# A change to a kernel

A Trainium2 kernel in Tile. Each change is traced through the code before it is run; then its result is given, and at the end why.

## The inputs

From the reference program:

~~~python
D_MODEL = 1024
BATCH = 1
SEQ = 512
DEPTH = 2
GRID_W = 64
ROPE_THETA = 10000.0
Q_BLOCK = 128
EPS = 1e-6
N_MIXERS = 2
N_MEM = 256
MEM_HEADS = 4
MEM_HEAD_DIM = 128
MEM_W = MEM_HEADS * MEM_HEAD_DIM
MLA_HEADS = 8
MLA_Q_RANK = 384
MLA_KV_RANK = 256
MLA_NOPE = 128
MLA_ROPE = 64
MLA_V = 128
MLA_IN_W = MLA_Q_RANK + MLA_KV_RANK + MLA_ROPE
GQA_HEADS = 8
GQA_KV_HEADS = 2
GQA_HEAD_DIM = 128
GQA_Q_W = GQA_HEADS * GQA_HEAD_DIM
GQA_KV_W = GQA_KV_HEADS * GQA_HEAD_DIM
GQA_IN_W = GQA_Q_W + 2 * GQA_KV_W
MIX_W = MLA_HEADS * MLA_V + MEM_W
D_FF = -(-8 * D_MODEL // (3 * 256)) * 256
kernel_name = "hybrid_mla_gqa_memory_encoder"
_drawn_inputs = setup_inputs
def setup_inputs(seed: int = 0) -> dict:
    key = jax.random.key(seed)
    ks = iter(jax.random.split(key, 32))
    n_mla = (DEPTH + 1) // 2
    n_gqa = DEPTH // 2
    def w(shape, fan_in):
        return jax.random.normal(next(ks), shape, jnp.float32) * (fan_in ** -0.5)
    def gain(shape):
        return 1.0 + 0.05 * jax.random.normal(next(ks), shape, jnp.float32)
    return {
        "x": jax.random.normal(next(ks), (BATCH, SEQ, D_MODEL), jnp.float32),
        "mem": jax.random.normal(next(ks), (BATCH, N_MEM, D_MODEL), jnp.float32),
        "mem_norm": gain((D_MODEL,)),
        "norm_mix": gain((DEPTH, D_MODEL)),
        "norm_ffn": gain((DEPTH, D_MODEL)),
        "w_out": w((DEPTH, MIX_W, D_MODEL), MIX_W),
        "w_mem_kv": w((DEPTH, D_MODEL, 2 * MEM_W), D_MODEL),
        "memq_norm": gain((DEPTH, MEM_HEAD_DIM)),
        "memk_norm": gain((DEPTH, MEM_HEAD_DIM)),
        "w_gate_up": w((DEPTH, D_MODEL, 2 * D_FF), D_MODEL),
        "w_down": w((DEPTH, D_FF, D_MODEL), D_FF),
        "mla_w_in": w((n_mla, D_MODEL, MLA_IN_W + MEM_W), D_MODEL),
        "mla_q_a_norm": gain((n_mla, MLA_Q_RANK)),
        "mla_w_q_b": w((n_mla, MLA_Q_RANK, MLA_HEADS * (MLA_NOPE + MLA_ROPE)), MLA_Q_RANK),
        "mla_kv_a_norm": gain((n_mla, MLA_KV_RANK)),
        "mla_w_kv_b": w((n_mla, MLA_KV_RANK, MLA_HEADS * (MLA_NOPE + MLA_V)), MLA_KV_RANK),
        "mla_q_norm": gain((n_mla, MLA_NOPE + MLA_ROPE)),
        "mla_k_norm": gain((n_mla, MLA_NOPE + MLA_ROPE)),
        "gqa_w_in": w((n_gqa, D_MODEL, GQA_IN_W + MEM_W), D_MODEL),
        "gqa_q_norm": gain((n_gqa, GQA_HEAD_DIM)),
        "gqa_k_norm": gain((n_gqa, GQA_HEAD_DIM)),
    }
def setup_inputs(seed=0):
    import zlib
    import numpy as np
    out = dict(_drawn_inputs(seed))
    spreads = {}
    factors = {'mem_norm': 8.0,
     'norm_mix': 5.588,
     'memq_norm': 8.0,
     'memk_norm': 8.0,
     'mla_q_a_norm': 8.0,
     'mla_kv_a_norm': 8.0,
     'mla_q_norm': 8.0,
     'mla_k_norm': 8.0,
     'gqa_q_norm': 8.0,
     'gqa_k_norm': 8.0}
    for name, (base, spread) in spreads.items():
        noise = np.random.default_rng([zlib.crc32(name.encode()), seed]).standard_normal(out[name].shape)
        drawn = base * np.exp(spread * noise) if base else spread * noise
        out[name] = __import__('jax').numpy.asarray(drawn.astype(out[name].dtype))
    for name, factor in factors.items():
        out[name] = (out[name] * factor).astype(out[name].dtype)
    return out
~~~

## The kernel

This version passes the check below. Parts that the changes do not touch are left out, as marked.

~~~python
import math
from contextlib import ExitStack
import numpy as np
import concourse.bass as bass
import concourse.tile as tile
from concourse import mybir
from concourse.masks import make_identity
from concourse._compat import with_exitstack
F32 = mybir.dt.float32
F32R = mybir.dt.float32r
I32 = mybir.dt.int32
AF = mybir.ActivationFunctionType
ALU = mybir.AluOpType
AX = mybir.AxisListType
P = 128
S = 512
D = 1024
NK = D // P
NM = 256
DFF = 2816
NF = DFF // P
EPS = 1e-6
GRID_W = 64
THETA = 10000.0
CFG = dict(mgap=3, mdel=7, warm=9, npre=(3, 3), pre=(6, 5), WC=512, mm=3, sc=3, tp=2, norm='V', G=33, T=9,
           W=7, WH=6, WF=3, RF=3, PR=4, delay=12, ssq='AV', ahead=1, gtag=('sc', 'mm', 'mm', 'mm'), LA=3, wlos='V',
           wloa='PPV', wlof='V', wlod='VP', scl='VVP', rm='VP', rad='P', hi='A', rawe='A', LW=2, tadd='V',
           r=(0.534, 0.925, 0.95, 5, 1.124, 0.86, 1.362))
G_MEM = 0
G_MIX = 8
G_FFN = 24
G_MEMQ = 40
G_MEMK = 42
G_QN = 44
G_KN = 45
G_QA = 46
G_KVA = 49
G_COLS = 51
@with_exitstack
def encoder_kernel(ctx: ExitStack, tc: tile.TileContext, a: dict, out: bass.AP):
    nc = tc.nc
    V, A, PE, GP = nc.vector, nc.scalar, nc.tensor, nc.gpsimd
    cp = ctx.enter_context(tc.tile_pool(name="cp", bufs=1))
    gp_ = ctx.enter_context(tc.tile_pool(name="gp", bufs=CFG["G"]))
    wpool = []
    def weight_pool(wide):
        if wpool:
            wpool[0][0].__exit__(None, None, None)
        guard = tc.tile_pool(name=nm("wp"), bufs=CFG["WF" if wide else "WH"], reuse_waits="tile")
        wpool[:] = [(guard, guard.__enter__(), 1024 if wide else CFG["WC"])]
    def wtile(dt, tag, bufs=None):
        return wpool[0][1].tile([P, wpool[0][2]], dt, tag=tag, name=nm(tag), **({"bufs": bufs} if bufs else {}))
    tp_ = ctx.enter_context(tc.tile_pool(name="tp", bufs=CFG["T"]))
    sp = ctx.enter_context(tc.tile_pool(name="sp", bufs=4))
    ps = ctx.enter_context(tc.tile_pool(name="ps", bufs=3, space=bass.MemoryType.PSUM))
    uid = [0]
    def nm(s):
        uid[0] += 1
        return f"{s}_{uid[0]}"
    def g4(shape=(P, 1024), dt=F32R, name="g"):
        return gp_.tile(list(shape), dt, tag="G", name=nm(name))
    def pair(dt=F32R, n=512, name="g"):
        t = g4((P, 2, 512), dt, name)
        return t[:, 0, :n], t[:, 1, :n]
    halves = {}
    def gt(shape=(P, 512), dt=F32R, kind=""):
        h = halves.pop((dt, kind), None)
        if h is None:
            h, halves[dt, kind] = pair(dt)
        if len(shape) == 2:
            return h[:, : shape[1]]
        if len(shape) == 3:
            return h.rearrange("p (a b) -> p a b", a=shape[1])
        return h.rearrange("p (a b c) -> p a b c", a=shape[1], b=shape[2])
    def tt(shape=(P, 512), dt=F32):
        return tp_.tile(list(shape), dt, tag="T", name=nm("t"))
    def pr():
        return tp_.tile([P, 512], F32, tag="pr", name=nm("pr"), bufs=CFG["PR"])
    def bank(tag):
        return ps.tile([P, 512], F32, tag=tag, name=nm(tag), bufs=CFG[tag])
    def small(n, tag, dt=F32, bufs=4):
        return sp.tile([P, 1 if n == 1 else 16], dt, tag=tag, name=nm(tag), bufs=bufs)[:, :n]
    def f(ap):
        return ap.bitcast(F32)
    weight_pool(False)
    idle = tt()
    V.memset(idle, 0.0)
    idle = idle.bitcast(mybir.dt.bfloat16)[:, :512]
    junk = cp.tile([P, P], F32, tag="junk", name="junk")
    A.activation(junk[:, :1], idle[:, :1], AF.Square)
    ib = bank("tp")
    for _ in range(CFG["warm"]):
        PE.matmul(ib, idle[:, :P], idle, start=True, stop=True)
    ident = cp.tile([P, P], F32, tag="ident", name="ident")
    make_identity(nc, ident)
    ones = cp.tile([P, 1], F32, tag="ones", name="ones")
    GP.memset(ones, 1.0)
    gains = cp.tile([P, G_COLS], F32, tag="gains", name="gains")
    nc.sync.dma_start(gains, a["gains"])
    junkv = cp.tile([P, P], F32, tag="junkv", name="junkv")
    def gcol(i):
        return gains[:, i : i + 1]
    def mm3(out, lh, rh, start, stop, skip=False):
        (lhi, llo), (rhi, rlo) = lh, rh
        PE.matmul(out, lhi, rhi, start=start, stop=False, skip_group_check=skip)
        PE.matmul(out, lhi, rlo, start=False, stop=False, skip_group_check=skip)
        PE.matmul(out, llo, rhi, start=False, stop=stop, skip_group_check=skip)
    cnt = {}
    def eng(kind):
        c = cnt.get(kind, 0)
        cnt[kind] = c + 1
        p = CFG[kind]
        return p[c % len(p)]
    phase = ["s"]
    def wsplit(raw, n, kind):
        hi, lo = wtile(F32R, "whi"), wtile(F32R, "wlo")
        A.copy(hi[:, :n], raw)
        (V if eng(kind) == "V" else GP).tensor_sub(lo[:, :n], raw, f(hi[:, :n]))
        return hi, lo
    nraw = [0]
    def load_raw(src, n):
        if wpool[0][2] == 1024:
            nraw[0] += 1
            raw = wtile(F32, "raw", CFG["RF"]) if nraw[0] % 2 and CFG["RF"] else g4(dt=F32, name="raw")
        else:
            raw = wtile(F32, "raw", CFG["W"])
        nc.sync.dma_start(raw[:, :n], src)
        return raw
    def load_w(src, n):
        return wsplit(load_raw(src, n)[:, :n], n, "wlo" + phase[0])
    def w_units(src, unit):
        n = src.shape[1] // unit
        per = max(1, wpool[0][2] // unit)
        nch = -(-n // per)
        u = 0
        for c in range(nch):
            m = (n - u + nch - c - 1) // (nch - c)
            w = load_w(src[:, u * unit : (u + m) * unit], m * unit)
            for j in range(m):
                yield wcols(w, j * unit, (j + 1) * unit)
            u += m
    def wcols(w, a0, a1):
        return w[0][:, a0:a1], w[1][:, a0:a1]
    def rsqrt(v, n):
# ... lines 145 to 151 left out
        for _ in range(2):
# ... lines 153 to 157 left out
        return y
    def token_rstd(ssq, n, d, tag):
        v = small(n, "rv")
        V.tensor_scalar(v, ssq, 1.0 / d, EPS, ALU.mult, ALU.add)
        y = rsqrt(v, n)
        r = small(2 * n, tag, bufs=1)
        V.tensor_copy(r[:, :n], y)
        V.tensor_mul(r[:, n:], y, y)
        return r[:, :n], r[:, n:]
    def head_scale(ssq, nt, nh, d, r, r2, tag="hs", bufs=3):
        n = nt * nh
        v = small(n, "rv")
# ... lines 170 to 183 left out
    def head_ssq(dst, src, nh, d):
        for h in range(nh):
            x = src[:, h * d : (h + 1) * d]
            if eng("ssq") == "A":
                A.activation(junk[:, :d], x, AF.Square, accum_out=dst[:, h : h + 1])
            else:
                V.scalar_tensor_tensor(junkv[:, :d], x, 1.0, x, ALU.mult, ALU.mult, accum_out=dst[:, h : h + 1])
    def split_gain(dst, src, g):
        if eng("hi") == "A":
            A.mul(dst[0], src, g)
        else:
            V.tensor_scalar_mul(dst[0], src, g)
        V.scalar_tensor_tensor(dst[1], src, g, f(dst[0]), ALU.mult, ALU.subtract)
    def split(dst, src):
        A.copy(dst[0], src)
        V.tensor_sub(dst[1], src, f(dst[0]))
    def acc_sq(acc, src, first):
        if first:
            A.activation(acc, src, AF.Square)
        else:
            s = tt()
            A.activation(s[:, : acc.shape[1]], src, AF.Square)
            V.tensor_add(acc, acc, s[:, : acc.shape[1]])
    def col_sums(dst, acc, nt):
        for t in range(nt):
            PE.matmul(dst[:, t : t + 1], acc[:, t * P : (t + 1) * P], ones, start=True, stop=True)
    def merge(*streams):
        live = [[off, i, g, w, False] for i, (g, w, off) in enumerate(streams)]
# ... lines 212 to 227 left out
    def pipe(stages, delay=None):
        pend = iter(())
        for head, tail in stages:
            c = 0.0
            for x in head:
                yield x
                c += x or 0.0
                if c >= (delay or CFG["delay"]):
                    y = next(pend, None)
                    if y is not None:
                        yield y
            yield from pend
            pend = tail
        yield from pend
    def run(g):
        for _ in g:
            pass
    def tsl(x, t):
        return x[0][:, t * P : (t + 1) * P], x[1][:, t * P : (t + 1) * P]
    def k_outer(outs, acts, src, ncols, tags):
        outs += [bank(tg)[:, :ncols] for tg in tags]
        nk = len(acts)
        for k, w in enumerate(w_units(src, ncols)):
            for t in range(4):
                mm3(outs[t], tsl(acts[k], t), w, k == 0, k == nk - 1)
            yield 12 * ncols / 2370
    TAGS4 = ["mm", "mm", "mm", "sc"]
    def transposes(dst, srcs):
        for i, s in enumerate(srcs):
            PE.transpose(dst[:, i * P : (i + 1) * P], s, ident)
    def rope(src, ct, st, nh, d, out):
# ... lines 259 to 275 left out
        e2.tensor_add(out.rearrange("p (h c d) -> p h c d", h=nh, c=2), m1, m2)
    def rope_tables(cs, rows, row0, d, ntab):
        t_cs = gt((P, 2, 4, d), F32) if 8 * d <= 512 else None
        if t_cs is None:
            t_c, t_s = [x.rearrange("p (t d) -> p t d", t=4) for x in pair(F32)]
        else:
            t_c, t_s = t_cs[:, 0], t_cs[:, 1]
        GP.dma_start(t_c, cs[0].rearrange("p (t d) -> p t d", t=4))
        GP.dma_start(t_s, cs[1].rearrange("p (t d) -> p t d", t=4))
        out = []
        for i in range(ntab):
            g = tt()[:, : 2 * d]
            GP.dma_start(g, rows[:, row0 + 2 * i * d : row0 + (2 * i + 2) * d])
            if t_cs is None:
                cg, sg = [x.rearrange("p (t d) -> p t d", t=4) for x in pair(F32)]
            else:
                both = gt((P, 2, 4, d), F32)
                cg, sg = both[:, 0], both[:, 1]
            GP.tensor_mul(cg, t_c, g[:, :d].unsqueeze(1).to_broadcast([P, 4, d]))
            GP.tensor_mul(sg, t_s, g[:, d : 2 * d].unsqueeze(1).to_broadcast([P, 4, d]))
            out.append((cg, sg))
        return out
    def bc_heads(ap, nh, d):
        return ap.unsqueeze(2).to_broadcast([P, nh, d])
    def scaled(src, hs, nh, d, x=None):
        x = tt()[:, : nh * d] if x is None else x
        e = GP if eng("scl") == "P" and src is x else V
        e.tensor_mul(x.rearrange("p (h d) -> p h d", h=nh), src.rearrange("p (h d) -> p h d", h=nh),
                     bc_heads(hs, nh, d))
        return x
    def raw_copy(src, n):
        x = tt()[:, :n]
        (A.copy if eng("rawe") == "A" else V.tensor_copy)(x, src)
        return x
    def heads_T(res, xs, cols, g, ntok=4):
        for c in cols:
            tb = bank("tp")
            transposes(tb, [x[:, c : c + P] for x in xs])
            q = pair()
            if g is None:
                split(q, tb)
            else:
                split_gain(q, tb, g)
            res.append(q)
            yield 0.5
    def proj2(outs, ws, acts, t, n, tag):
        b = bank(tag)[:, :n]
        for k, w in enumerate(ws):
            mm3(b, tsl(acts[k], t), w, k == 0, k == len(ws) - 1)
        outs.append(b)
    def flat_scale(x, hs, d):
        n = hs.shape[1]
        x3 = x.rearrange("p (h d) -> p h d", h=n)
        (GP if eng("scl") == "P" else V).tensor_mul(x3, x3, bc_heads(hs, n, d))
    ncnt = [0]
    def norm(p, rs):
        e = CFG["norm"][ncnt[0] % len(CFG["norm"])]
        ncnt[0] += 1
        if e == "V":
            V.tensor_scalar_mul(p, p, rs)
        elif e == "A":
            A.mul(p, p, rs)
        else:
            GP.tensor_mul(p, p, rs.to_broadcast(list(p.shape)))
    def softmax_p(sc, n, scale_ap):
        negm = small(1, "negm", bufs=6)
        V.tensor_reduce(negm, sc, AX.X, ALU.max, negate=True)
# ... lines 343 to 371 left out
    class SelfUnit:
        o = {}
        pt = {}
        def __init__(self, key, q, ready, get, otag):
            self.key, self.q, self.ready, self.get, self.otag = key, q, ready, get, otag
        def front(self):
            passes, vt, scales, out = self.get()
            q = self.q
            sc = bank("sc")
            for i, (lq, rk) in enumerate(passes):
                PE.matmul(sc, lq[:, q * P : (q + 1) * P], rk, start=i == 0, stop=i == len(passes) - 1)
            self.p = softmax_p(sc, S, None if scales is None else scales[q])
            return 0.22 * len(passes)
# ... lines 385 to 406 left out
    class MemUnit:
        o = {}
        def __init__(self, key, half, ready, get, otag):
            self.key, self.half, self.ready, self.get, self.otag = key, half, ready, get, otag
        def front(self):
# ... lines 412 to 431 left out
        def back(self):
# ... lines 433 to 442 left out
            if half == 0:
                self.o[self.key] = bank(self.otag)
            o = self.o[self.key]
            for k in range(2):
# ... lines 447 to 450 left out
    def hd(v, h):
        return v[0][:, h * P : (h + 1) * P], v[1][:, h * P : (h + 1) * P]
    r_mem, r2_mem, acc_m = [], [], []
    def mem_part(l, c, outs):
        outs += [bank("mm"), bank("mm")]
        m = None
        per = CFG["WC"] // NM
        for k, w in enumerate(w_units(a["w_mkv"][l, c], 512)):
            if k % per == 0:
                n = min(per, NK - k) * NM
# ... lines 461 to 464 left out
            if l == c == 0:
                if k == 0:
                    acc_m.append(gt(dt=F32)[:, :NM])
                acc_sq(acc_m[0], m[:, (k % per) * NM : (k % per + 1) * NM], k == 0)
            for t in range(2):
                mm3(outs[t], tsl(h, t), w, k == 0, k == NK - 1)
            yield 1.3
    def mem_stages(l, kts, vts):
        xs, ssqs = [], []
        def k_head():
            outs = []
            yield from mem_part(l, 0, outs)
            xs.extend(raw_copy(o, 512) for o in outs)
            ssq = small(8, "ssqm")
            for t in range(2):
                head_ssq(ssq[:, 4 * t : 4 * t + 4], xs[t], 4, P)
            ssqs.append(ssq)
        def k_tail():
            if l == 0:
                mst = bank("tp")
                col_sums(mst, acc_m[0], 2)
                for x, y in zip((r_mem, r2_mem), token_rstd(mst[:, :2], 2, D, "rmem")):
                    x.append(y)
            hs = head_scale(ssqs[0], 2, 4, P, r_mem[0], r2_mem[0])
            for t in range(2):
                flat_scale(xs[t], hs[:, 4 * t : 4 * t + 4], P)
            for _ in range(CFG["mgap"]):
                yield 0.01
            for pr in range(2):
                tb = bank("tp")
                transposes(tb, [xs[t][:, (2 * pr + j) * P : (2 * pr + j + 1) * P] for j in range(2) for t in range(2)])
                kt = pair()
                split_gain(kt, tb, gcol(G_MEMK + l))
                for j in range(2):
                    kts.append((kt[0][:, j * NM : (j + 1) * NM], kt[1][:, j * NM : (j + 1) * NM]))
                yield 0.5
        def v_head():
            outs = []
            yield from mem_part(l, 1, outs)
            for t in range(2):
                v = pair()
                split_gain(v, outs[t], r_mem[0][:, t : t + 1])
                vts.append(v)
        return [(k_head(), k_tail()), (v_head(), iter(()))]
    OTAG = ("mm", "mm", "mm", "sc")
    def out_block(l, c, kp, bs, ts, acts):
        w = list(w_units(a["w_out"][l, c, kp], 512))
        for t in ts:
            for j in range(2):
                i = 2 * kp + j
                mm3(bs[t], tsl(acts[i], t), w[j], i == 0, i == 11)
    def out_prefix(l, acts, banks, n, tag, ready):
        while not ready():
            yield None
        banks += [bank(tag) for _ in range(n)]
        for kp in range(3):
            out_block(l, 0, kp, banks, range(n), acts)
            yield 1.36 * n
    def x_T(X, k):
        tb = bank("tp")
        transposes(tb, [X[t][:, k * P : (k + 1) * P] for t in range(4)])
        return tb
    def add_x(X, c, bs, sq, first=None):
        for t in range(4):
            xc = X[t][:, c * 512 : (c + 1) * 512]
            V.tensor_add(xc, bs[t], xc)
            A.activation(tt(), xc, AF.Square, accum_out=sq[:, 4 * c + t : 4 * c + t + 1])
    def w_out(l, acts, banks, X, g0):
        sq = small(8, f"sq{l}", bufs=1)
        if l == 0:
            for t in range(4):
                X[t] = g4(dt=F32, name="x")
                nc.sync.dma_start(X[t], a["x"][t])
        R = [[g4((P, 2, 512), F32, "hr") for _ in range(2)] for _ in range(2)]
        ops = {}
        def rows(c):
            for k in range(4):
                A.mul(R[c][k // 2][:, k % 2], x_T(X, 4 * c + k), gcol(g0 + 4 * c + k))
            return [[r[:, :, h * 256 : (h + 1) * 256] for r in R[c]] for h in range(2)]
        def operand(name, src):
            ops[name] = []
            for i in range(2):
                o = g4((P, 2, 2, 256), name="op")
                split((o[:, 0], o[:, 1]), src[i])
                ops[name].append(o)
        def sums(x, y):
            o = g4((P, 2, 512), F32, "hs").rearrange("p a (b c) -> p (a b) c", b=2)
            o = [o[:, 2 * i : 2 * i + 2] for i in range(2)]
            for i in range(2):
                V.tensor_sub(o[i], x[i], y[i]) if y is not None else None
            return o
        for c in range(2):
            if c == 0:
                bs = list(banks) + [bank(OTAG[t]) for t in range(len(banks), 4)]
                rest = list(range(len(banks), 4))
                for kp in range(3):
                    out_block(l, 0, kp, bs, rest, acts)
                for kp in range(3, 6):
                    out_block(l, 0, kp, bs, range(4), acts)
            else:
                bs = [bank(x) for x in ("sc", "sc", "mm", "mm")]
                for kp in range(6):
                    out_block(l, 1, kp, bs, range(4), acts)
                    if kp == 1:
                        a11, a21 = rows(0)
                        operand("A11", a11)
                        s3 = sums(a11, a21)
                        operand("S3", s3)
            add_x(X, c, bs, sq)
        a12, a22 = rows(1)
        operand("A12", a12)
        s1 = g4((P, 2, 2, 256), F32, "hs")
        for i in range(2):
            V.tensor_add(s1[:, i], a21[i], a22[i])
        s1 = [s1[:, i] for i in range(2)]
        operand("S1", s1)
        s2 = sums(s1, a11)
        operand("S2", s2)
        operand("A22", a22)
        operand("S4", sums(a12, s2))
        tot = small(4, "sqt")
        V.tensor_add(tot, sq[:, :4], sq[:, 4:])
        r, _ = token_rstd(tot, 4, D, f"rf{l}")
        return ops, r
    PROD = ["P1", "P7", "P2", "P5", "P6", "P4", "P3"]
    AOP = dict(P1="A11", P7="S3", P2="A12", P5="S1", P6="S2", P4="A22", P3="S4")
    def ffn(l, X, ops, r, emit):
        phase[0] = "f"
        NG = 6
        raws = {}
        AT = [g4((P, 2, 512), F32, "at") for _ in range(NF // 2)]
        def width(g):
            return 512 if g < 5 else 256
        def ntile(g):
            return 2 if g < 5 else 1
        def load_q(g, q):
            if g < NG:
                src = [a["w_gu"][l, g, q, i] for i in range(2)] if g < 5 else [a["w_gl"][l, q]]
                raws[g, q] = [load_raw(x, 1024) for x in src]
        def tadd(o, x, y):
            (V if eng("tadd") == "V" else GP).tensor_sub(o, x, y)
        def prep(g, p, i):
            b11, b12, b21, b22 = [raws[g, q][i] if (g, q) in raws else None for q in range(4)]
            if p == "P1":
                src = b11
            elif p == "P7":
                tadd(b11, b12, b11)
                tadd(b12, b22, b12)
                src = b12
            elif p == "P2":
                src = b21
            elif p == "P5":
                src = b11
            elif p == "P6":
                tadd(b11, b22, b11)
                src = b11
            elif p == "P4":
                tadd(b11, b21, b11)
                src = b11
            else:
                src = b22
            return wsplit(src, 1024, "wlof")
        steps = [(g, p, i) for g in range(NG) for p in PROD for i in range(ntile(g))]
        ready = {}
        nprep = [0]
        def ahead(n):
            while nprep[0] < min(n, len(steps)):
                g, p, i = steps[nprep[0]]
                if i == 0:
                    for q in {"P1": [1, 3], "P7": [2], "P5": []}.get(p, []):
                        if (g, q) not in raws:
                            load_q(g, q)
                    if p == "P6":
                        load_q(g + 1, 0)
                    if p == "P3":
                        load_q(g + 1, 1)
                ready[g, p, i] = prep(g, p, i)
                nprep[0] += 1
        load_q(0, 0)
        st = {}
        def two():
            return [tt() for _ in range(2)]
        def act_T(g, act):
            n = width(g)
            for j in range(n // P):
                fb = 4 * g + j
                tb = bank("tp")
                transposes(tb, [act[t][:, j * P : (j + 1) * P] for t in range(4)])
                A.copy(AT[fb // 2][:, fb % 2], tb)
        def post(g, p):
            n = width(g)
            if p == "P1":
                st["p1"] = two()
                for t in range(2):
                    A.copy(st["p1"][t][:, :n], st["A"][t])
            elif p == "P7":
                st["p7"] = two()
                for t in range(2):
                    A.copy(st["p7"][t][:, :n], st["B"][t])
            elif p == "P2":
                st["gs"] = [pr(), pr()]
                for t in range(2):
                    A.activation(st["gs"][t][:, :n], st["A"][t], AF.Silu, scale=r[:, t : t + 1])
            elif p == "P5":
                st["p5"] = two()
                for t in range(2):
                    A.copy(st["p5"][t][:, :n], st["C"][t])
                    GP.tensor_add(st["p5"][t][:, :n], st["p5"][t][:, :n], st["p7"][t][:, :n])
            elif p == "P6":
                for t in range(2):
                    w, z = st["p1"][t][:, :n], st["p5"][t][:, :n]
                    V.tensor_add(w, st["D"][t], w)
                    GP.tensor_add(z, z, w)
            elif p == "P4":
                for t in range(2):
                    w, z, q = [st[x][t][:, :n] for x in ("p1", "p5", "p7")]
                    V.tensor_add(q, st["B"][t], w)
                    A.activation(q, q, AF.Silu, scale=r[:, 2 + t : 3 + t])
                    V.scalar_tensor_tensor(z, z, r[:, 2 + t : 3 + t], q, ALU.mult, ALU.mult)
            else:
                for t in range(2):
                    w, q = st["p1"][t][:, :n], st["gs"][t][:, :n]
                    V.tensor_add(w, st["C"][t], w)
                    V.scalar_tensor_tensor(w, w, r[:, t : t + 1], q, ALU.mult, ALU.mult)
                return [st["p1"][0], st["p1"][1], st["p5"][0], st["p5"][1]]
        BANK = dict(P1="A", P7="B", P2="A", P5="C", P6="D", P4="B", P3="C")
        pend = None
        s = 0
        for g in range(NG):
            n = width(g)
            for p in PROD:
                bk = BANK[p]
                first = p in ("P1", "P7", "P5", "P6")
                if first:
                    st[bk] = [bank(x)[:, :n] for x in ("mm", "sc")]
                for i in range(ntile(g)):
                    ahead(s + 1 + CFG["LW"])
                    hi, lo = ready.pop((g, p, i))
                    per = 1024 // n
                    for j in range(per):
                        k = i * per + j
                        o = ops[AOP[p]][k // 2]
                        for t in range(2):
                            lh = o[:, 0, k % 2, t * P : (t + 1) * P], o[:, 1, k % 2, t * P : (t + 1) * P]
                            mm3(st[bk][t], lh, (hi[:, j * n : (j + 1) * n], lo[:, j * n : (j + 1) * n]),
                                first and k == 0, k == 3, skip=p in ("P2", "P4", "P3"))
                    s += 1
                act = post(g, p)
                if p == "P1" and pend is not None:
                    act_T(g - 1, pend)
                    pend = None
            pend = act
        sq = small(8, f"sd{l}", bufs=1)
        ws = {}
        def load_d(c, kp):
            if kp < NF // 2:
                ws[c, kp] = load_w(a["w_dn"][l, c, kp], 1024)
        asp = {}
        def split_a(kp):
            if kp < NF // 2 and kp not in asp:
                hi, lo = g4(name="ah"), g4(name="al")
                x = AT[kp].rearrange("p a b -> p (a b)")
                A.copy(hi, x)
                (V if eng("wlod") == "V" else GP).tensor_sub(lo, x, f(hi))
                asp[kp] = (hi, lo)
        for kp in range(2):
            split_a(kp)
            load_d(0, kp)
        act_T(NG - 1, pend)
        for c in range(2):
            bs = [bank(x) for x in ("mm", "sc", "mm", "sc")]
            for kp in range(NF // 2):
                split_a(kp + 2)
                if (c, kp) not in ws:
                    load_d(c, kp)
                hi, lo = ws.pop((c, kp))
                ah, al = asp[kp]
                for t in range(4):
                    for j in range(2):
                        cs_ = slice(j * 512 + t * P, j * 512 + (t + 1) * P)
                        mm3(bs[t], (ah[:, cs_], al[:, cs_]), (hi[:, j * 512 : (j + 1) * 512], lo[:, j * 512 : (j + 1) * 512]),
                            kp == j == 0, kp == NF // 2 - 1 and j == 1)
                if c == 0 and kp + 2 < NF // 2 and (c, kp + 2) not in ws:
                    load_d(c, kp + 2)
                elif c == 1 and kp + 1 < NF // 2:
                    load_d(c, kp + 1)
                if c == 1 and kp == 2:
                    emit(0)
            if c == 0:
                load_d(1, 0)
            if l == 0:
                add_x(X, c, bs, sq)
            else:
                for t in range(4):
                    xc = X[t][:, c * 512 : (c + 1) * 512]
                    V.tensor_add(xc, bs[t], xc)
                    nc.sync.dma_start(out[t * P : (t + 1) * P, c * 512 : (c + 1) * 512], xc)
        emit(1)
        phase[0] = "a"
        if l == 0:
            tot = small(4, "sqt")
            V.tensor_add(tot, sq[:, :4], sq[:, 4:])
            return tot
    MSC = P ** -0.5
    QSC = 192 ** -0.5
    R = CFG["r"]
    h0 = []
    cb = [bank(t) for t in ("mm", "mm", "mm", "sc", "sc")]
    xts = []
    def load_x(k):
        if k < NK:
            xt = gt(dt=F32, kind="x")
            nc.sync.dma_start(xt, a["xT"][k])
            xts.append(xt)
    acc_x = gt(dt=F32)
    load_x(0)
    for k in range(NK):
        ws = list(w_units(a["w_cin"][k], P))
        load_x(k + 1)
        xt = xts[k]
# ... lines 785 to 834 left out
        hs = head_scale(sk, 4, 1, 64, r0, r02)
# ... lines 836 to 843 left out
    def kma_tail():
        yield from heads_T(mq, xa, [64, 64 + P], gcol(G_MEMQ))
        tb = bank("tp")
        transposes(tb, [kr_[0][:, t * P : (t + 1) * P] for t in range(4)])
        kpe.extend(pair())
        split(kpe, tb)
        yield 0.5
    def kmb_head():
        ob = []
        yield from k_outer(ob, h0, a["w_kmb"], 256, TAGS4)
        xb.extend(raw_copy(o, 256) for o in ob)
        for t in range(4):
            head_ssq(smq[:, 8 + 2 * t : 10 + 2 * t], xb[t], 2, P)
        phase[0] = "a"
    kh, qh, qp, vt = [], [], [], []
    COLS = [h * P for h in range(4)]
    def q_group(g, tag, qxs, pxs):
        ws = list(w_units(a["w_qb"][g], 384))
# ... lines 862 to 880 left out
        hs = small(16, "hs", bufs=3)
# ... lines 882 to 901 left out
        ws = list(w_units(a["w_kvb"][g], 512))
# ... lines 903 to 915 left out
        hs = head_scale(ssq, 4, 2, P, rkv, rkv2)
# ... lines 917 to 919 left out
    def pe_T(prs):
        for h in range(2):
            tb = bank("tp")
            transposes(tb, [prs[t][:, h * P : (h + 1) * P] for t in range(4)])
            q = gt(kind="qp")
            A.copy(q, tb)
            V.tensor_sub(q[64:], tb[64:], f(q[64:]))
            qp.append(q)
            yield 0.5
    def group_stages(g, tag):
        xq, xk, xp = [], [], []
        def kv_head():
            while g > CFG["ahead"] and outs[2 * (g - CFG["ahead"]) - 1] is None:
                yield None
            yield from kv_group(g, tag, xk)
        return [(q_group(g, tag, xq, xp), chain(heads_T(qh, xq, [0, P], gcol(G_QN)), pe_T(xp))),
                (kv_head(), heads_T(kh, xk, [0, P], gcol(G_KN)))]
    def chain(*gs):
        for g in gs:
            yield from g
    outs = [None] * 12
    done = [0]
    def head0(h):
        def get():
            if outs[h] is None:
                outs[h] = pair()
            passes = [(qh[h][0], kh[h][0]), (qh[h][1], kh[h][0]), (qh[h][0], kh[h][1]),
                      (qp[h], kpe[0]), (qp[h], kpe[1])]
            g = h // 2
            return passes, [hd(v, h % 2) for v in vt[4 * g : 4 * g + 4]], None, outs[h]
        def ready():
            return min(len(qh), len(kh), len(qp)) > h and len(vt) >= 4 * (h // 2) + 4 and len(kpe) == 2
        return [SelfUnit((0, h), q, ready, get, "sc") for q in range(4)]
    mkt, mvt, sq0 = [], [], []
    def memhead(l, h, mq_, mkt_, mvt_, scales, outs_):
        def get():
            if outs_[8 + h] is None:
                outs_[8 + h] = pair()
            return mq_[h], mkt_[h], [hd(v, h) for v in mvt_], scales(h), outs_[8 + h]
        def ready():
            return len(mq_) > h and len(mkt_) > h and len(mvt_) == 2
        return [MemUnit((l, h), half, ready, get, "sc") for half in range(2)]
    def scales0(h):
        if not sq0:
            v = small(16, "rv")
            o = small(16, "sq0", bufs=1)
# ... lines 966 to 971 left out
            V.tensor_mul(o4, y.rearrange("p (c t h) -> p c t h", c=2, t=4), r4)
            sq0.append(o4)
        return sq0[0][:, h // 2, :, h % 2]
    banks = []
    def mem_first():
        while len(xb) < 4:
            yield None
        yield 0.0
    units = []
    for h in range(8):
        units += head0(h)
    for h in range(4):
        units += memhead(0, h, mq, mkt, mvt, scales0, outs)
    merge((units_stream(units), R[0], 0),
          (pipe([(kma_head(), kma_tail()), (kmb_head(), heads_T(mq, xb, [0, P], gcol(G_MEMQ)))]
                + [st for g in range(4) for st in group_stages(g, CFG["gtag"][g])]), R[1], 0),
          (chain(mem_first(), pipe(mem_stages(0, mkt, mvt), CFG["mdel"])), R[2], R[3]),
          (out_prefix(0, outs, banks, CFG["npre"][0], "mm", lambda: (0, CFG["pre"][0]) in fin and len(mvt) == 2), 1, 0))
    X = [None] * 4
    weight_pool(True)
    h1 = []
    hs, r = w_out(0, outs, banks, X, G_FFN)
    def emit0(c):
        for k in range(4):
            h = pair()
            split_gain(h, x_T(X, 4 * c + k), gcol(G_MIX + 8 + 4 * c + k))
            h1.append(h)
    sq1 = ffn(0, X, hs, r, emit0)
    weight_pool(False)
    tab_q1, tab_k1 = rope_tables(a["rope_gqa"], a["rows"], 384, 128, 2)
    rr = []
    kh1, vt1, qh1, mq1, qsc = [], [], [], [], []
    def gin(outs_, i):
        return k_outer(outs_, h1, a["w_gin"][i], 512, TAGS4)
    kvo, krs = [], []
    def kv1_head():
        o = []
        yield from gin(o, 0)
        kvo.extend(raw_copy(x, 512) for x in o)
        r1, r12 = token_rstd(sq1, 4, D, "r1")
        r1s = small(4, "r1s", bufs=1)
        V.tensor_scalar_mul(r1s, r1, MSC)
        rr.extend((r1, r12, r1s))
        ssq = small(8, "ssq")
        for t in range(4):
            head_ssq(ssq[:, 2 * t : 2 * t + 2], kvo[t], 2, P)
        hs = head_scale(ssq, 4, 2, P, r1, r12)
        for t in range(4):
            v = gt((P, 2, 256))
            split_gain((v[:, 0], v[:, 1]), kvo[t][:, 256:], r1[:, t : t + 1])
            vt1.append((v[:, 0], v[:, 1]))
            x = kvo[t][:, :256]
            flat_scale(x, hs[:, 2 * t : 2 * t + 2], P)
            krs.append(rope(x, tab_k1[0][:, t], tab_k1[1][:, t], 2, P, None))
    def q1_head(c, xs):
        qo = []
        yield from gin(qo, 2 + c)
        ssq = small(16, "ssq")
        qo = [raw_copy(x, 512) for x in qo]
        for t in range(4):
            head_ssq(ssq[:, 4 * t : 4 * t + 4], qo[t], 4, P)
            xs.append(rope(qo[t], tab_q1[0][:, t], tab_q1[1][:, t], 4, P, None))
        qsc.append(head_scale(ssq, 4, 4, P, rr[2], rr[1], f"qs{c}", 1))
    smem = []
    qmo = []
    def qm1_head():
        o = []
        yield from gin(o, 1)
        qmo.extend(raw_copy(x, 512) for x in o)
        sq = small(16, "ssq")
        for t in range(4):
            head_ssq(sq[:, 4 * t : 4 * t + 4], qmo[t], 4, P)
        smem.append(head_scale(sq, 4, 4, P, rr[2], rr[1], "smem", 1))
    COLS = [h * P for h in range(4)]
    outs1 = [None] * 12
    def head1(h):
        kv = h // 4
        def get():
            if outs1[h] is None:
                outs1[h] = pair()
            k, q, sc = kh1[kv], qh1[h], qsc[kv]
            passes = [(q[0], k[0]), (q[1], k[0]), (q[0], k[1])]
            return (passes, [hd(v, kv) for v in vt1],
                    [sc[:, 4 * t + h % 4 : 4 * t + h % 4 + 1] for t in range(4)], outs1[h])
        return [SelfUnit((1, h), q, lambda: len(qh1) > h, get, "sc") for q in range(4)]
    xq0, xq1 = [], []
    mkt1, mvt1 = [], []
    banks = []
    units = []
    for h in range(8):
        units += head1(h)
    for h in range(4):
        units += memhead(1, h, mq1, mkt1, mvt1, lambda h: smem[0].rearrange("p (t h) -> p t h", t=4)[:, :, h], outs1)
    kv_s = [(kv1_head(), heads_T(kh1, krs, [0, P], None))]
    q_s = [(q1_head(0, xq0), heads_T(qh1, xq0, COLS, None)), (q1_head(1, xq1), heads_T(qh1, xq1, COLS, None))]
    qm_s = [(qm1_head(), heads_T(mq1, qmo, COLS, gcol(G_MEMQ + 1)))]
    m_s = mem_stages(1, mkt1, mvt1)
    merge((units_stream(units), R[4], 0),
          (pipe(kv_s + q_s + qm_s + m_s), R[5], 0),
          (out_prefix(1, outs1, banks, CFG["npre"][1], "mm", lambda: (1, CFG["pre"][1]) in fin and len(mvt1) == 2), 1, 0))
    weight_pool(True)
    hs, r = w_out(1, outs1, banks, X, G_FFN + 8)
    def emit1(c):
        pass
    ffn(1, X, hs, r, emit1)
    wpool[0][0].__exit__(None, None, None)
def _rope_const(seq, dim):
    rows = seq // GRID_W
    row = np.repeat(np.arange(rows, dtype=np.float32), GRID_W)
    col = np.tile(np.arange(GRID_W, dtype=np.float32), rows)
    ax = dim // 2
    inv = np.float32(THETA) ** (-np.arange(0, ax, 2, dtype=np.float32) / np.float32(ax))
    inv = inv.astype(np.float32)
    ar = (row[:, None] * inv).astype(np.float32)
    ac = (col[:, None] * inv).astype(np.float32)
    c = np.concatenate([np.cos(ar), np.cos(ar), np.cos(ac), np.cos(ac)], 1).astype(np.float32)
    s = np.concatenate([-np.sin(ar), np.sin(ar), -np.sin(ac), np.sin(ac)], 1).astype(np.float32)
    cs = np.stack([c, s])
    return np.ascontiguousarray(cs.reshape(2, 4, P, dim).transpose(0, 2, 1, 3).reshape(2, P, 4 * dim))
def _swap(g):
    e = g.shape[0] // 4
    return g.reshape(2, 2, e)[:, ::-1].reshape(-1)
def _pk(w, n):
    k, c = w.shape
    return w.reshape(k // (P * n), n, P, c).transpose(0, 2, 1, 3).reshape(k // (P * n), P, n * c)
def _cols(v):
    return v.reshape(-1, P).T
def _layout(i):
# ... lines 1100 to 1110 left out
    q2, q2s = np.tile(qn[P:], 2), np.tile(_swap(qn[P:]), 2)
    rows = np.concatenate([q2, q2s, kn[P:], _swap(kn[P:]), gq, _swap(gq), gk, _swap(gk)])
    arr["rows"] = np.broadcast_to(rows, (P, rows.shape[0]))
    arr["rope_mla"] = _rope_const(S, 64)
    arr["rope_mla2"] = np.tile(arr["rope_mla"].reshape(2, P, 4, 1, 64), (1, 1, 1, 2, 1)).reshape(2, P, 512)
# ... lines 1116 to 1127 left out
    arr["x"] = x.reshape(4, P, D)
    w = i["w_out"]
    arr["w_out"] = w.reshape(2, 6, 2, P, 2, 512).transpose(0, 4, 1, 3, 2, 5).reshape(2, 2, 6, P, 1024)
    w = i["w_gate_up"].reshape(2, 2, 4, P, 2, DFF)
    m = w[..., :2560].reshape(2, 2, 2, 2, P, 2, 5, 512)
    arr["w_gu"] = m.transpose(0, 6, 1, 5, 2, 4, 3, 7).reshape(2, 5, 4, 2, P, 1024)
    arr["w_gl"] = w[..., 2560:].transpose(0, 1, 4, 3, 2, 5).reshape(2, 4, P, 1024)
    w = i["w_down"].reshape(2, NF // 2, 2, P, 2, 512)
    arr["w_dn"] = w.transpose(0, 4, 1, 3, 2, 5).reshape(2, 2, NF // 2, P, 1024)
    w = i["gqa_w_in"][0]
    arr["w_gin"] = np.stack([_pk(w[:, c : c + 512], NK)[0] for c in (1024, 1536, 0, 512)])
    return {k: np.ascontiguousarray(v) for k, v in arr.items()}
def kernel(**inputs):
    import concourse.bacc as _bacc
    import concourse.tile as _tile
    from concourse import mybir as _mybir
    from concourse.bass_utils import run_bass_kernel_spmd as _run
    lay = _layout({k: np.asarray(v) for k, v in inputs.items()})
    nc = _bacc.Bacc("TRN2", target_bir_lowering=False, num_devices=1)
    arrays, aps = {}, {}
    for name, v in lay.items():
        arrays[f"in_{name}"] = v
        aps[name] = nc.dram_tensor(f"in_{name}", v.shape, _mybir.dt.from_np(v.dtype), kind="ExternalInput").ap()
    out = nc.dram_tensor("out", (S, D), F32, kind="ExternalOutput").ap()
# ... lines 1152 to 1156 left out
~~~

## The check

Each version is built for the chip and then run in the instruction-level simulator with its race detector on. The run must end, and the outputs must be finite and agree with the reference within bounds. A version can fail by a data race, a semaphore race, a deadlock, NaN or inf, wrong values, a read of memory that it has not written, or a refusal by the build. The simulator fills memory that was never written with NaN and refuses most reads of bytes that still belong to an earlier tile. Tile gives a tile its slot at its first write; tiles of one tag take their slots in the order in which the code first writes them, while other ready work may be reordered; a deadlock over slots is found when the kernel is built. The race detector takes semaphore waits and drains, with what follows from them, as order. Queue order serves between TensorE's matmuls and transposes, except in the row-tile case below; on another engine it does not order a compute instruction's write after an earlier compute instruction's read, whatever the distance. It also counts as data races, when nothing orders them, two engines on one PSUM bank and 32-partition quadrant, reads included; two matmuls from different row tiles of one tiling mode into one bank and quadrant; and two Pool instructions in which different Q7 cores both read or both write the same 16 partitions, the cores being counted from each operand's start partition. A wait on an engine's compute instruction covers its earlier compute instructions. Most reads of SBUF or PSUM bytes last written under another tensor's name are refused, padding included.

## Change 1, to the kernel above

~~~diff
--- before.py
+++ after.py
@@ -82,6 +82,7 @@
         return sp.tile([P, 1 if n == 1 else 16], dt, tag=tag, name=nm(tag), bufs=bufs)[:, :n]
     def f(ap):
         return ap.bitcast(F32)
+    sp.tile([P, 16], F32, tag="pad", name="pad", bufs=1)
     weight_pool(False)
     idle = tt()
     V.memset(idle, 0.0)
@@ -513,13 +514,13 @@
             for j in range(2):
                 i = 2 * kp + j
                 mm3(bs[t], tsl(acts[i], t), w[j], i == 0, i == 11)
+            yield 1.36
     def out_prefix(l, acts, banks, n, tag, ready):
         while not ready():
             yield None
         banks += [bank(tag) for _ in range(n)]
         for kp in range(3):
-            out_block(l, 0, kp, banks, range(n), acts)
-            yield 1.36 * n
+            yield from out_block(l, 0, kp, banks, range(n), acts)
     def x_T(X, k):
         tb = bank("tp")
         transposes(tb, [X[t][:, k * P : (k + 1) * P] for t in range(4)])
@@ -529,70 +530,79 @@
             xc = X[t][:, c * 512 : (c + 1) * 512]
             V.tensor_add(xc, bs[t], xc)
             A.activation(tt(), xc, AF.Square, accum_out=sq[:, 4 * c + t : 4 * c + t + 1])
-    def w_out(l, acts, banks, X, g0):
+    def w_out(l, acts, banks, X, g0, early):
         sq = small(8, f"sq{l}", bufs=1)
-        if l == 0:
-            for t in range(4):
-                X[t] = g4(dt=F32, name="x")
-                nc.sync.dma_start(X[t], a["x"][t])
         R = [[g4((P, 2, 512), F32, "hr") for _ in range(2)] for _ in range(2)]
-        ops = {}
-        def rows(c):
+        rows = [[[r[:, :, h * 256 : (h + 1) * 256] for r in R[c]] for h in range(2)] for c in range(2)]
+        tmp = {}
+        def scale_rows(c):
             for k in range(4):
                 A.mul(R[c][k // 2][:, k % 2], x_T(X, 4 * c + k), gcol(g0 + 4 * c + k))
-            return [[r[:, :, h * 256 : (h + 1) * 256] for r in R[c]] for h in range(2)]
-        def operand(name, src):
-            ops[name] = []
+        def operand(src):
+            res = []
             for i in range(2):
                 o = g4((P, 2, 2, 256), name="op")
                 split((o[:, 0], o[:, 1]), src[i])
-                ops[name].append(o)
-        def sums(x, y):
-            o = g4((P, 2, 512), F32, "hs").rearrange("p a (b c) -> p (a b) c", b=2)
-            o = [o[:, 2 * i : 2 * i + 2] for i in range(2)]
+                res.append(o)
+            return res
+        def sums(x, y, op):
+            o = g4((P, 2, 2, 256), F32, "hs")
+            o = [o[:, i] for i in range(2)]
             for i in range(2):
-                V.tensor_sub(o[i], x[i], y[i]) if y is not None else None
+                op(o[i], x[i], y[i])
             return o
+        def get(name):
+            (a11, a21), (a12, a22) = rows
+            if name == "A11":
+                return operand(a11)
+            if name == "S3":
+                return operand(sums(a11, a21, V.tensor_sub))
+            if name == "A12":
+                scale_rows(1)
+                return operand(a12)
+            if name == "S1":
+                tmp["S1"] = sums(a21, a22, V.tensor_add)
+                return operand(tmp["S1"])
+            if name == "S2":
+                tmp["S2"] = sums(tmp["S1"], a11, V.tensor_sub)
+                return operand(tmp["S2"])
+            if name == "A22":
+                return operand(a22)
+            return operand(sums(a12, tmp["S2"], V.tensor_sub))
         for c in range(2):
             if c == 0:
                 bs = list(banks) + [bank(OTAG[t]) for t in range(len(banks), 4)]
                 rest = list(range(len(banks), 4))
                 for kp in range(3):
-                    out_block(l, 0, kp, bs, rest, acts)
+                    run(out_block(l, 0, kp, bs, rest, acts))
+                    if kp == 1 and l == 0:
+                        for t in range(4):
+                            X[t] = g4(dt=F32, name="x")
+                            nc.sync.dma_start(X[t], a["x"][t])
                 for kp in range(3, 6):
-                    out_block(l, 0, kp, bs, range(4), acts)
+                    run(out_block(l, 0, kp, bs, range(4), acts))
             else:
                 bs = [bank(x) for x in ("sc", "sc", "mm", "mm")]
                 for kp in range(6):
-                    out_block(l, 1, kp, bs, range(4), acts)
+                    run(out_block(l, 1, kp, bs, range(4), acts))
                     if kp == 1:
-                        a11, a21 = rows(0)
-                        operand("A11", a11)
-                        s3 = sums(a11, a21)
-                        operand("S3", s3)
+                        scale_rows(0)
+                    elif kp in (3, 4):
+                        early(get)
             add_x(X, c, bs, sq)
-        a12, a22 = rows(1)
-        operand("A12", a12)
-        s1 = g4((P, 2, 2, 256), F32, "hs")
-        for i in range(2):
-            V.tensor_add(s1[:, i], a21[i], a22[i])
-        s1 = [s1[:, i] for i in range(2)]
-        operand("S1", s1)
-        s2 = sums(s1, a11)
-        operand("S2", s2)
-        operand("A22", a22)
-        operand("S4", sums(a12, s2))
-        tot = small(4, "sqt")
-        V.tensor_add(tot, sq[:, :4], sq[:, 4:])
-        r, _ = token_rstd(tot, 4, D, f"rf{l}")
-        return ops, r
+        def stats():
+            tot = small(4, "sqt")
+            V.tensor_add(tot, sq[:, :4], sq[:, 4:])
+            return token_rstd(tot, 4, D, f"rf{l}")[0]
+        return stats
     PROD = ["P1", "P7", "P2", "P5", "P6", "P4", "P3"]
     AOP = dict(P1="A11", P7="S3", P2="A12", P5="S1", P6="S2", P4="A22", P3="S4")
-    def ffn(l, X, ops, r, emit):
+    def ffn(l, X, acts, banks, g0, emit):
         phase[0] = "f"
         NG = 6
         raws = {}
-        AT = [g4((P, 2, 512), F32, "at") for _ in range(NF // 2)]
+        ops = {}
+        AT = {}
         def width(g):
             return 512 if g < 5 else 256
         def ntile(g):
@@ -630,6 +640,8 @@
         def ahead(n):
             while nprep[0] < min(n, len(steps)):
                 g, p, i = steps[nprep[0]]
+                if g == i == 0:
+                    ops[p] = getop[0](AOP[p])
                 if i == 0:
                     for q in {"P1": [1, 3], "P7": [2], "P5": []}.get(p, []):
                         if (g, q) not in raws:
@@ -640,7 +652,15 @@
                         load_q(g + 1, 1)
                 ready[g, p, i] = prep(g, p, i)
                 nprep[0] += 1
-        load_q(0, 0)
+        getop = [None]
+        def early(get):
+            if getop[0] is None:
+                getop[0] = get
+                load_q(0, 0)
+                ahead(2)
+            else:
+                ahead(3)
+        stats = w_out(l, acts, banks, X, g0, early)
         st = {}
         def two():
             return [tt() for _ in range(2)]
@@ -648,6 +668,8 @@
             n = width(g)
             for j in range(n // P):
                 fb = 4 * g + j
+                if fb % 2 == 0:
+                    AT[fb // 2] = g4((P, 2, 512), F32, "at")
                 tb = bank("tp")
                 transposes(tb, [act[t][:, j * P : (j + 1) * P] for t in range(4)])
                 A.copy(AT[fb // 2][:, fb % 2], tb)
@@ -703,13 +725,15 @@
                     per = 1024 // n
                     for j in range(per):
                         k = i * per + j
-                        o = ops[AOP[p]][k // 2]
+                        o = ops[p][k // 2]
                         for t in range(2):
                             lh = o[:, 0, k % 2, t * P : (t + 1) * P], o[:, 1, k % 2, t * P : (t + 1) * P]
                             mm3(st[bk][t], lh, (hi[:, j * n : (j + 1) * n], lo[:, j * n : (j + 1) * n]),
                                 first and k == 0, k == 3, skip=p in ("P2", "P4", "P3"))
                     s += 1
                 act = post(g, p)
+                if g == 0 and p == "P7":
+                    r = stats()
                 if p == "P1" and pend is not None:
                     act_T(g - 1, pend)
                     pend = None
@@ -990,13 +1014,12 @@
     X = [None] * 4
     weight_pool(True)
     h1 = []
-    hs, r = w_out(0, outs, banks, X, G_FFN)
     def emit0(c):
         for k in range(4):
             h = pair()
             split_gain(h, x_T(X, 4 * c + k), gcol(G_MIX + 8 + 4 * c + k))
             h1.append(h)
-    sq1 = ffn(0, X, hs, r, emit0)
+    sq1 = ffn(0, X, outs, banks, G_FFN, emit0)
     weight_pool(False)
     tab_q1, tab_k1 = rope_tables(a["rope_gqa"], a["rows"], 384, 128, 2)
     rr = []
@@ -1070,10 +1093,9 @@
           (pipe(kv_s + q_s + qm_s + m_s), R[5], 0),
           (out_prefix(1, outs1, banks, CFG["npre"][1], "mm", lambda: (1, CFG["pre"][1]) in fin and len(mvt1) == 2), 1, 0))
     weight_pool(True)
-    hs, r = w_out(1, outs1, banks, X, G_FFN + 8)
     def emit1(c):
         pass
-    ffn(1, X, hs, r, emit1)
+    ffn(1, X, outs1, banks, G_FFN + 8, emit1)
     wpool[0][0].__exit__(None, None, None)
 def _rope_const(seq, dim):
     rows = seq // GRID_W
~~~

### Trace

1. The diff, hunk by hunk.
   - `sp.tile([P, 16], ... tag="pad")`: one 64-byte tile per partition, never written or read.
   - `out_block` becomes a generator with one yield per `t`; `out_prefix` uses `yield from`.
   - `w_out` takes `early`. The X loads (4 tiles, tag G) move to after `kp == 1` of `c == 0`. The operands are made on demand by `get(name)`. In `c == 1`, `scale_rows(0)` follows kp 1, and `early(get)` follows kp 3 and kp 4. It returns `stats`.
   - `ffn` calls `w_out` itself. `ahead` builds `ops[p]` at `g == i == 0`. `early` runs `load_q(0, 0)` and `ahead(2)`, then `ahead(3)`. Tags touched: raw, whi, wlo, G.
   - AT tiles are made at first use in `act_T`. `r = stats()` follows P7 of g 0. The call sites change.

2. The pad tile. No instruction touches it, so no unwritten read arises, and its growth is 64 bytes at most.

3. `out_block` as a generator. Does every caller drain it? `out_prefix` uses `yield from`, and `w_out` wraps all three calls in `run(...)`. With n = 3, the prefix banks get i = 0..5 in kp order before `w_out` continues them. `start` comes at i == 0 and `stop` at i == 11, one group per bank, so the `first_mm` clear comes once for each. Closed.

4. X loads. X[t] is first read in `add_x(X, 0, ...)`, after kp 5, and written by the DMA after kp 1. For l == 1 the X tiles are the old ones. The writer precedes the reader under the same name, so no unwritten read arises.

5. Operands. `rows` are views of R. R[0] is filled by `scale_rows(0)` after kp 1 of c 1, when X columns 0..511 are final from `add_x` c 0. A11 and S3 read only R[0]. A12 calls `scale_rows(1)` first and is fetched only in step P2, after `w_out` has returned, so `add_x` for c 1 precedes it. S1 sets `tmp["S1"]` before S2 reads it, and S2 precedes S4. PROD order is P1, P7, P2, P5, P6, P4, P3, giving A11, S3, A12, S1, S2, A22, S4. Values and order agree with the old code. The new `hs` shape (P, 2, 2, 256) gives the same halves of two 256-wide rows.

6. `r` is a local of `ffn`, assigned after `post(0, "P7")`. Its first use is in `post(0, "P2")`. Bound in time.

7. PSUM for early FFN work. c 1 takes two sc and two mm banks of three each. `st["A"]` takes one mm and one sc, so P1's matmuls need no bank that c 1 still holds. No bank question remains there.

8. Slots of whi/wlo. `CFG["WF"]` = 3. Each `load_w` in `w_out` is one tile per kp (width 1024, unit 512, per 2, one chunk). Tag order around the early calls is:
   kp3, P1_0, P1_1, kp4, P7_0, kp5, P7_1.
   Is kp5 starved? P1_0, P1_1 and P7_0 then hold all three slots. P1_0 is released by P1's matmuls on `i == 0`, which need only A11 and free banks, and may be reordered ahead of kp5's blocked ones. So kp5 alone can proceed, and this point does not close a cycle.

9. Slots of raw. `load_raw` in the wide pool: `raw = wtile(F32, "raw", CFG["RF"]) if nraw[0] % 2 ... else g4(...)`, RF = 3. The count for layer 0:
   - The narrow pool does not count, so nraw starts at 0.
   - c 0: kp 0..2 for `rest` = [3] gives 3 loads (npre is 3, so `banks` holds 3). kp 3..5 gives 3 more: nraw 6.
   - c 1: kp 0, 1, 2, 3 gives 4 more: nraw 10.
   - `early` after kp 3: `load_q(0, 0)` takes 11 (raw) and 12 (G).
   - `ahead(2)`, step P1_0: `{"P1": [1, 3]}` loads q1 as 13 (raw), 14 (G), and q3 as 15 (raw), 16 (G). Step P1_1 loads nothing.
   - c 1 kp 4: load 17, odd, so tag raw.

10. Who holds the three raw slots when load 17 wants one? They are `raws[0, 0][0]` (b11), `raws[0, 1][0]` (b12) and `raws[0, 3][0]` (b22), all for i = 0. Earlier w_out tiles 1..9 are released by their own splits and do not help, since the three quarters come after them and fill the tag. Last uses from `prep`:
   - b11: P1, P7, P5, P6, P4, so released at P4.
   - b12: `tadd(b11, b12, b11)`, `tadd(b12, b22, b12)`, then `src = b12` into `wsplit`. Released after P7_0's split.
   - b22: P7, P6, P3, so released at P3.
   The earliest release is b12's, after P7_0's `A.copy(hi[:, :n], raw)` and the `tensor_sub`.

11. Can P7_0's split run while load 17 waits? `wsplit` first writes `hi` of tag whi. The code writes kp4's whi first: `run(out_block(l, 1, 4, ...))` comes before `early(get)` at kp 4, which does `ahead(3)`. Tiles of one tag are first written in code order, so P7_0's whi must follow kp4's whi. A free whi slot (P1_0 and P1_1 occupy two of three) does not help, because the order within the tag is what binds. kp4's whi is written by `A.copy(hi, raw)` from load 17.

12. The circle: load 17 waits for a raw slot; the first one free is b12's, after P7_0's split; that split's `hi` waits behind kp4's `hi`; kp4's `hi` reads load 17. Does reordering of other ready work break it? P1's matmuls may run and free P1_0's and P1_1's whi, but that releases no raw tile. The two `tadd`s of P7_0 may run, yet b12 is still read by the split. b11 and b22 are released by later whi tiles still, behind P7_0's. Nothing breaks it.

13. Does the parity deserve a second look? With nraw odd before `early`, the G side would take load 17. The printed counts give 10, since `load_raw` is reached in the wide pool only through `w_out` before then. The old code had all `w_out` loads precede the first quarter load, so this interleaving is new.

14. Remaining places. G at this point: outs at most 12, X 4, R[0] 2, A11 2 and raws 3 make at most 23 of 33 besides leftovers in `halves`, whose number depends on lines left out. AT tiles are written before `split_a` reads them, including the last by `act_T(NG - 1, pend)`: `split_a(0)` and `split_a(1)` use AT[0] and AT[1], filled by `act_T(g - 1, pend)` at g 1, and the last AT[10] is needed at kp 8. No further fault shows.

15. Weighing. The raw/whi circle in layer 0, between kp 4 of c 1 and the first P7 split, holds on any schedule that keeps the tag order, and it is met when the build places slots. The forecast is a deadlock found at build, with some doubt left for the parity count.

Verdict before the run: it deadlocks (chance of passing: 9 in 100).

### Result

The version deadlocked.

~~~text
DeadlockException: Deadlock detected!
Tile raw_922_3893 (needed by I-3894, InstDMACopy from kernel.py::128) is waiting for a slot of tag 'raw' of pool 'wp_857' (bufs=3); all of that tag's slots are held by raw_910_3867, raw_914_3877, raw_916_3881.
If the tiles on a line above must be live at the same time, raise bufs= for their tag or give some of them another tag.
  line 1174, in kernel: with _tile.TileContext(nc) as tc:
~~~

## Trying a fix

Step 12 found this circle: raw_922_3893 is kp 4's load 17, the needed tile, and raw_910_3867, raw_914_3877 and raw_916_3881 are b11, b12 and b22. A repair must put kp 4's load and splits before the first early call, and kp 5's before the second.

~~~diff
--- before.py
+++ after.py
@@ -509,6 +509,7 @@
         return [(k_head(), k_tail()), (v_head(), iter(()))]
     OTAG = ("mm", "mm", "mm", "sc")
-    def out_block(l, c, kp, bs, ts, acts):
-        w = list(w_units(a["w_out"][l, c, kp], 512))
+    def out_block(l, c, kp, bs, ts, acts, w=None):
+        if w is None:
+            w = list(w_units(a["w_out"][l, c, kp], 512))
         for t in ts:
             for j in range(2):
@@ -584,6 +585,8 @@
             else:
                 bs = [bank(x) for x in ("sc", "sc", "mm", "mm")]
+                nxt = None
                 for kp in range(6):
-                    run(out_block(l, 1, kp, bs, range(4), acts))
+                    run(out_block(l, 1, kp, bs, range(4), acts, nxt))
+                    nxt = list(w_units(a["w_out"][l, 1, kp + 1], 512)) if kp in (3, 4) else None
                     if kp == 1:
                         scale_rows(0)
~~~

Load 11 is now kp 4's, split before P1_0, so q3's raw tile can take its slot. Load 18, kp 5's, falls on tag G. Load 19 waits for b12's second tile, which P7_1 frees without needing 19. The whi order becomes kp4, P1_0, P1_1, kp5, P7_0, and kp 4's and kp 5's matmuls free slots unaided. Layer 1 starts with even parity too. The risk is a G shortage beside left-out holders, at most about 28 of 33 counted, or a fault hidden so far. Chance of passing: 80 in 100.

The patched version passed the check.

The run confirms that no deadlock over slots remains and that the values agree; the patched version was not run on a chip. The patch cures the fault: the loads and splits of `kp` 4 move ahead of the first quarters, and those of `kp` 5 ahead of the quarters loaded for P7 and of P7_0's split. `ahead(2)` and `ahead(3)` stay, so no part of the change is given up, though P1's splits now stand behind those of `kp` 4. The new `hi` and raw orders were tested together, and the G count was not tested by itself. The "must" of the try is too strong. With only the load and splits of `kp` 4 moved, the load of `kp` 5 would be number 20, on G, so by this count its `hi` would wait for no raw slot (not run). Another tag or more slots, as the message proposes, would be other ways to take kp 4's load out of the circle, if the memory allows (not run).

## Why change 1 failed

The deciding rule comes from the stated check: tiles of one tag are first written in code order. A load must therefore not wait for a slot whose release needs a tile that stands, in its own tag, behind a tile that is filled from that load. Here P7_0's `hi` stands behind kp 4's `hi`, both of tag `whi`. Before the change, `load_q(0, 0)` ran after `w_out` had returned, so every output weight load and split was already written ahead of the first quarter.

On a chip. The build stops while the instructions are being ordered, so no program exists and nothing reaches a chip.

The trace in hindsight. Steps 9 to 12 decided it: the count of 10 loads, load 17 on tag `raw`, b12 as the first release, and the `whi` order that closes the circle. The holders in the message settle the parity doubt of step 15.

Step 13 has a false clause: "the G side would take load 17". With `nraw` at 11 before `early`, load 17 is a quarter on `raw`, and the load of `kp` 4 is number 18, on G. The P7 step in `ahead(3)` would then take 19 (`raw`) and 20 (G), and `kp` 5 would be load 21 on `raw`. Loads 19 and 21 would be blocked by the i = 1 quarters, since P7_1's split comes later in code (not run). The patched version also puts the i = 1 quarters on `raw`, but its load of `kp` 5 is number 18, on G, ahead of load 19.

Step 14's G total rested partly on left-out lines. The patched version's pass shows no second fault.

To carry over. When a change loads a later phase's long-lived tiles between loads of an earlier phase on one tag, count which loads fall on that tag and check whether every release that could serve the waiting load needs a tile that stands, in its own tag, behind one filled from that load. A release that comes later in the code need not close a circle, as load 19 of the patched version shows.
